# A change to a kernel

A Trainium2 kernel in Tile. Each change is traced through the code before it is run; then its result is given, and at the end why.

## The inputs

From the reference program:

~~~python
D_MODEL = 1024
BATCH = 1
SEQ = 256
DEPTH = 2
HEAD_DIM = 64
DIL_GROUPS = ((128, 1), (512, 4), (2048, 16))
HEADS_PER_DIL_GROUP = 4
N_HEADS_A = HEADS_PER_DIL_GROUP * len(DIL_GROUPS)
N_HEADS_B = 6
N_HEADS_C = 6
N_HEADS = N_HEADS_A + N_HEADS_B + N_HEADS_C
MIX_WIDTH = N_HEADS * HEAD_DIM
WIDTH_A = HEADS_PER_DIL_GROUP * HEAD_DIM
WIDTH_B = N_HEADS_B * HEAD_DIM
WIDTH_C = N_HEADS_C * HEAD_DIM
ROPE_DIM = HEAD_DIM // 4
ROPE_THETA = 500000.0
MOBA_BLOCK = 256
MOBA_TOPK = 3
MOBA_QCHUNK = 32
SB_QBLOCK = 128
D_FF = 4 * D_MODEL
N_BRANCHES = 3
NORM_EPS = 1e-6
IN_COLS = 3 * MIX_WIDTH + N_BRANCHES * D_MODEL
GRID_W = 64
CTX_LEN = 256
MIX_WIDTH_2 = D_MODEL
GROUP_WIDTH = MIX_WIDTH_2 // 2
N_Q_HEADS = GROUP_WIDTH // HEAD_DIM
N_KV_HEADS = N_Q_HEADS // 4
KV_WIDTH = N_KV_HEADS * HEAD_DIM
HYENA_WIDTH = GROUP_WIDTH
HYENA_ORDER = 2
HYENA_SHORT_CONV = 3
HYENA_EMB = 33
HYENA_HIDDEN = 64
HYENA_DECAY_TARGET = 1e-2
HYENA_SHORT_DECAY_PCT = 0.3
Q_BLOCK = 128
def setup_inputs(seed=0):
    out = dict(first_inputs(seed))
    for name, value in second_inputs(seed + 1).items():
        if name != "x":
            out[name + "_2"] = value
    return out
def setup_inputs(seed=0):
    import zlib
    import numpy as np
    out = dict(_drawn_inputs(seed))
    spreads = {}
    factors = {'glob_q_norm_2': 8.0,
     'glob_k_norm_2': 8.0,
     'hy_conv_b_2': 2.932,
     'win_q_norm_2': 8.0,
     'win_k_norm_2': 8.0,
     'win_sink_2': 8.0,
     'nat_q_norm_2': 8.0,
     'nat_k_norm_2': 8.0,
     'nat_rpb_2': 36.111}
    for name, (base, spread) in spreads.items():
        noise = np.random.default_rng([zlib.crc32(name.encode()), seed]).standard_normal(out[name].shape)
        drawn = base * np.exp(spread * noise) if base else spread * noise
        out[name] = jnp.asarray(drawn.astype(out[name].dtype))
    for name, factor in factors.items():
        out[name] = (out[name] * factor).astype(out[name].dtype)
    return out
~~~

## The kernel

This version passes the check below. Parts that the changes do not touch are left out, as marked.

~~~python
import functools
import math
from contextlib import ExitStack
import numpy as np
import concourse.bass as bass
import concourse.tile as tile
from concourse import mybir
F32 = mybir.dt.float32
F32R = mybir.dt.float32r
AF = mybir.ActivationFunctionType
ALU = mybir.AluOpType
PSUM = bass.MemoryType.PSUM
P = 128
T = 256
D = 1024
NCH = D // P
EPS = 1e-6
NEG = -1e30
# ... lines 19 to 27 left out
def _consts1():
# ... lines 29 to 32 left out
    add = lambda m: np.where(m, 0.0, NEG).astype(np.float32)
# ... lines 34 to 38 left out
    rc, rs = _rope1()
    kk = np.arange(P)
    tri = -(kk[:, None] >= kk[None, :]).astype(np.float32)
    parts = {
# ... lines 43 to 60 left out
QK_ORDER = QK_A + QK_B + QK_C
GATE_ORDER = [b * 8 + 2 * i + j for i in range(4) for b in range(3) for j in range(2)]
HYPOS = 33
PERM = np.concatenate([np.arange(64) + 64 * h for p in range(4) for h in (p, p + 4)])
def _consts2():
    t = np.arange(T)
    row, col = (t // 64).astype(np.float32), (t % 64).astype(np.float32)
# ... lines 68 to 74 left out
    blk = np.zeros((P, P), np.float32)
    blk[:64, :64] = blk[64:, 64:] = 1.0 / 64
    q, k = np.arange(T)[:, None], np.arange(T)[None, :]
    band = np.where(np.abs(q - k) <= 128, 0.0, NEG).astype(np.float32)
    return {"blk": np.concatenate([blk, np.ones((P, P), np.float32)], 1), "rope2": np.concatenate([c, s], 1),
            "band": np.concatenate([band[:P], band[P:]], 1)}
def _hyena_consts():
# ... lines 82 to 96 left out
    sh = t + 0.5
# ... lines 98 to 110 left out
SHUF1 = [i ^ 1 for i in range(32)]
# ... lines 112 to 117 left out
def _layout(inputs):
    a = {k: np.asarray(v) for k, v in inputs.items()}
    out = {}
    fm = lambda x: x.T.reshape(NCH, P, -1).transpose(1, 0, 2)
    out["x"], out["ctx"] = fm(a["x"][0]), fm(a["ctx_2"][0])
    qk, vv, gt, oo, uu, dd = [], [], [], [], [], []
    for l in range(2):
        w = a["w_in"][l]
        cols = np.concatenate([np.arange(P) + (0 if t == "q" else 1536) + P * i for t, i in QK_ORDER])
        qk.append(_fm_tiles(w[:, cols]))
        vv.append(_tm_tiles(w[:, 3072:4608], 384))
        cols = np.concatenate([np.arange(P) + 4608 + P * i for i in GATE_ORDER])
# ... lines 130 to 136 left out
    col = lambda v: v.reshape(-1, P).T
# ... lines 138 to 140 left out
    at = lambda names, sizes: dict(zip(names, np.cumsum((0,) + sizes)))
    off = at(("aq", "ak", "av", "hu", "ag", "hg"), (512, 128, 128, 1536, 512, 512))
    r = lambda t, n, p=False: off[t] + (PERM if p else np.arange(n))
    cols = np.concatenate([r("hu", 1536), r("ak", 256), r("aq", 512, True), r("ag", 512, True), r("hg", 512)])
    out["w2e"] = _fm_tiles(w[0][:, cols])
    off = at(("wq", "wk", "wv", "nq", "nk", "nv", "wg", "ng"), (512, 128, 128, 512, 512, 512, 512, 512))
    cols = np.concatenate([r("wk", 256), r("nk", 512), r("wq", 512, True), r("nq", 512), r("wg", 512, True), r("ng", 512)])
    out["w2o"] = _fm_tiles(w[1][:, cols])
    out["w2v"] = _tm_tiles(w[1][:, r("nv", 512)], T, 4)
    rows = np.concatenate([PERM, np.arange(512) + 512])
    out["wo2"] = np.stack([_fm_tiles(a["w_out_2"][l][rows]) for l in range(2)])
# ... lines 152 to 174 left out
    bias = np.where(ok[None], a["nat_rpb_2"][0][:, ri, ci], np.float32(NEG))
# ... lines 176 to 178 left out
class _K:
    NU = {"u": 36, "v": 16}
    def __init__(self, tc, ctx, ins):
        self.tc, self.nc, self.ins = tc, tc.nc, ins
        pool = lambda n, **kw: ctx.enter_context(tc.tile_pool(name=n, bufs=1, **kw))
        self.res, self.wp, self.up, self.tp = pool("res"), pool("w"), pool("u"), pool("t")
        self.ps = pool("ps", space=PSUM)
        self.log_table, self.tanhs = None, []
        self.pending, self.rate = [], 1
        self.flows, self.tail = [], None
    def psum(self, tag="mm"):
        return self.ps.tile([P, 512], F32, name="ps_" + tag, tag=tag, bufs={"mm": 3, "s": 2, "n": 1, "t": 1, "o": 1}[tag])
    def u(self, name, dtype=F32, tag="u"):
        return self.up.tile([P, 512], dtype, name=name, tag=tag, bufs=self.NU[tag])
# ... lines 193 to 195 left out
    def t2(self, name, dtype=F32, tag="q"):
        return self.tp.tile([P, 512], dtype, name=name, tag="t2" + tag, bufs={"a": 8, "q": 4, "h": 4}[tag])
    def t1(self, name, cols=T, tag="q"):
        if cols != T:
            return self.tp.tile([P, cols], F32, name=name, tag=f"t{cols}", bufs=24)
        return self.tp.tile([P, T], F32, name=name, tag="t1" + tag, bufs={"a": 2, "q": 4}[tag])
    def tmp(self, name, cols):
        return self.t1(name) if cols == T else self.t2(name)
    def load(self, src, name="c", tag="u"):
        t = self.u(name, tag=tag)
        t = t[:src.shape[0], :src.shape[1]]
        self.nc.sync.dma_start(t, src)
        return t
# ... lines 209 to 213 left out
    def table(self, after=(), name="natural_log_exp_and_others"):
        return self.behind(self.nc.scalar.preload_act_table_set(name), after)
    def split(self, hi, lo, v):
        self.nc.scalar.copy(hi, v)
        self.nc.vector.tensor_sub(lo, v, hi)
    def raw(self, src, n=1024):
        t = self.wp.tile([P, 1024], F32, name="raw", tag="raw", bufs=5)
        self.nc.sync.dma_start(t[:, :n], src)
        return t[:, :n]
    def weights(self, src, n=1024):
        raw = self.raw(src, n)
        hi = self.wp.tile([P, 1024], F32R, name="hi", tag="hi", bufs=3)
        lo = self.wp.tile([P, 1024], F32R, name="lo", tag="lo", bufs=3)
        self.split(hi[:, :n], lo[:, :n], raw)
        for _ in range(self.rate):
            if self.pending:
                self.pending.pop(0)()
        return hi, lo
    def pause(self, n=1):
        while n and self.flows:
            if next(self.flows[0], self) is self:
                self.flows.pop(0)
            else:
                n -= 1
    def drain(self, n=100):
        for flow in self.flows[:n]:
            for _ in flow:
                pass
        self.flows = self.flows[n:]
    def settle(self):
        if self.tail:
            fn, self.tail = self.tail, None
            fn()
    def mm3(self, out, w, x, start, stop):
        mm = self.nc.tensor.matmul
        (wh, wl), (xh, xl) = w, x
        mm(out, wh, xh, start=start, stop=False)
        mm(out, wh, xl, start=False, stop=False)
        mm(out, wl, xh, start=False, stop=stop)
    def fm(self, *args):
        _run(self.fmg(*args))
    def fmg(self, out, w, at, acts, start=True, stop=True):
        hi, lo = w
        n = len(acts)
        for c in range(n):
            s = slice((at + c) * P, (at + c + 1) * P)
            self.mm3(out, (hi[:, s], lo[:, s]), acts[c], start and c == 0, stop and c == n - 1)
            if c % 4 == 3:
                yield
    def tm(self, srcs, n, h, emit):
        acc = [self.psum() for _ in range(2)]
        for c2, src in enumerate(srcs):
            hi, lo = self.weights(src, 2 * n)
            for t, p in enumerate(acc):
                s = slice(t * P, (t + 1) * P)
                for c in (2 * c2, 2 * c2 + 1):
                    cs = slice((c % 2) * n, (c % 2 + 1) * n)
                    xh, xl = h[c]
                    self.mm3(p[:, :n], (xh[:, s], xl[:, s]), (hi[:, cs], lo[:, cs]), c == 0, c == NCH - 1)
                yield
        for t, p in enumerate(acc):
            emit(t, p[:, :n])
    def rsqrt(self, r, v, t):
        nc = self.nc
        self.last_ln = nc.scalar.activation(r, v, AF.Ln, bias=self.eps[:v.shape[0]])
        if self.log_table:
            self.behind(self.last_ln, [self.log_table])
        nc.scalar.activation(r, r, AF.Exp, scale=-0.5)
        nc.vector.scalar_tensor_tensor(t, v, EPS, r, op0=ALU.add, op1=ALU.mult)
        nc.vector.scalar_tensor_tensor(t, t, -0.5, r, op0=ALU.mult, op1=ALU.mult)
        nc.vector.scalar_tensor_tensor(r, t, 1.5, r, op0=ALU.add, op1=ALU.mult)
    def acc(self):
        return _Squares(self)
    def rstd(self, acc):
        p = self.psum("n")
        acc.mean(p[:, :T])
        r = self.tp.tile([P, T], F32, name="rstd", tag="rstd", bufs=3)
        self.rsqrt(r, p[:, :T], self.t1("nt"))
        return r
    def sigmoids(self, pairs):
# ... lines 294 to 296 left out
        self.table(done)
    def exp(self, *args, **kw):
        self.last_exp = self.nc.scalar.activation(*args, **kw)
    def exp_rows(self, sb, mn, scale, src=None):
        ls = self.t1("ls", 1)
        self.exp(sb, sb if src is None else src, AF.Exp, scale=scale, bias=mn, accum_out=ls)
        return ls
class _Squares:
    def __init__(self, k):
        self.k, self.sum = k, k.tp.tile([P, T], F32, name="acc", tag="acc", bufs=2)
    def add(self, c, x, g=1.0):
# ... lines 308 to 311 left out
        sq = self.k.tp.tile([P, T], F32, name="sq", tag="sq", bufs=2)
        nc.scalar.activation(sq, x, AF.Square, scale=g)
        if c == NCH - 1:
            self.last = sq
        else:
            nc.gpsimd.tensor_add(self.sum, self.sum, sq)
    def mean(self, p):
        for i, a in enumerate((self.sum, self.last)):
            self.k.nc.tensor.matmul(p, self.k.mean, a, start=i == 0, stop=i == 1)
    def mean_tok(self, p, t):
        for i, a in enumerate((self.sum, self.last)):
            self.k.nc.tensor.matmul(p, a[:, t * P:(t + 1) * P], self.k.mean[:, :2], start=i == 0, stop=i == 1)
def _run(pieces):
    for _ in pieces:
        pass
def _flow(parts):
    tail = None
    for part in parts:
        while True:
            try:
                next(part)
            except StopIteration as e:
                if tail:
                    tail()
                tail = e.value
                break
            if tail:
                tail()
                tail = None
            yield
    if tail:
        tail()
def _bc(ap, n):
    return ap[:, None, :].to_broadcast([P, n, ap.shape[-1]])
def _v3(t):
    return t.rearrange("p (a b) -> p a b", b=T)
# ... lines 348 to 353 stand in the diff
    def gx(c, gi):
        g = g1[:, gi * 8 + c:gi * 8 + c + 1]
        hi, lo = k.pair("h")
        nc.scalar.activation(hi, x[c], AF.Copy, scale=g)
        nc.vector.scalar_tensor_tensor(lo, x[c], g, hi, op0=ALU.mult, op1=ALU.subtract)
        return hi, lo
    h = [gx(c, 2 * layers[0]) for c in range(NCH)]
    acc = None
    for l in layers:
        rstd = rtok = None
        qkt, vt, oT = {}, {}, []
        ct = [k.load(ins["c1"][:, 256 + 512 * i:768 + 512 * i], "c1") for i in range(5)]
        ropec, ropes = ct[0][:, :T], ct[0][:, T:]
        maska = (ct[1][:, :384], (ct[2], ct[3][:, :T]))
        maskb = (ct[1][:, 384:], (ct[3][:, T:],))
        maskc, tri = ct[4][:, :384], ct[4][:, 384:]
        def rstd_tok():
            p = k.psum("n")
            for t in range(2):
                acc.mean_tok(p[:, 2 * t:2 * t + 2], t)
            r = k.t1("rtok", 4)
            k.rsqrt(r, p[:, :4], k.t1("ntok", 4))
            return r
        def qk_block(b, rope):
            nonlocal rstd, rtok, acc
            p = k.psum()
            for f in range(2):
                yield from k.fmg(p[:, f * T:(f + 1) * T], first.pop() if first else k.weights(ins["wqk"][l, 2 * b + f]), 0, h)
            if acc is None:
                acc = k.acc()
                for c in range(NCH):
                    acc.add(c, x[c])
# ... lines 386 to 388 left out
            if rope:
                qs, sh = k.t2("qs"), k.t2("sh")
                nc.vector.tensor_tensor(_v3(qs), _v3(p), _bc(rstd, 2), op=ALU.mult)
                nc.vector.stream_shuffle(sh, qs, SHUF8)
                nc.vector.tensor_tensor(_v3(sh), _v3(sh), _bc(ropes, 2), op=ALU.mult)
                nc.vector.tensor_tensor(_v3(qs), _v3(qs), _bc(ropec, 2), op=ALU.mult)
                nc.vector.tensor_add(out, qs, sh)
            else:
                nc.vector.tensor_tensor(_v3(out), _v3(p), _bc(rstd, 2), op=ALU.mult)
            for f in range(2):
                qkt[QK_ORDER[2 * b + f]] = out[:, f * T:(f + 1) * T]
        def v_group(n):
# ... lines 401 to 404 left out
            yield from k.tm([ins["wv"][l, n, i] for i in range(4)], 384, h, emit)
        def pv(o, heads, pT, start, stop):
            for t in range(2):
                for half in range(2):
                    n, off = divmod(heads[half], 6)
                    out, p = (o[_half(half), P * t:T], pT[half][:, T * t:T * t + T - P * t])
                    nc.tensor.matmul(out, vt[n, t][:, off * 64:off * 64 + 64], p, start=start and t == 0, stop=stop and t == 1)
        def softmax_pair(hs, masks):
            ng = len(hs[0])
            prob = []
            for qt in range(2):
                nk = (qt + 1) * P
                sbs = [[k.t2("sb", tag="a")] + ([k.t1("sb", tag="a")] if ng * nk > 512 else []) for _ in range(2)]
                prev = [1e30, 1e30]
                per = 512 // nk
                for i, g in enumerate(range(0, ng, per)):
                    n = min(ng - g, per)
                    sp = [k.psum("s") for _ in range(2)]
                    for j in range(n):
                        for half in range(2):
                            hd, ps = hs[half][g + j], _half(half)
                            nc.tensor.matmul(sp[half][:, j * nk:(j + 1) * nk], qkt["q", hd // 2][ps, qt * P:(qt + 1) * P],
                                             qkt["k", hd // 2][ps, :nk], start=True, stop=True)
                    mask = masks[1][i] if qt else masks[0]
                    for half in range(2):
                        mn = k.t1("mn", 1)
                        nc.vector.tensor_tensor_reduce(out=sbs[half][i][:, :n * nk], in0=sp[half][:, :n * nk], in1=mask, scale=-0.125,
                                                       scalar=prev[half], op0=ALU.add, op1=ALU.min, accum_out=mn)
                        prev[half] = mn
                    if g + per < ng:
                        k.pause(PA[0])
                for half in range(2):
                    sb = [s[:, :min(512, ng * nk - 512 * i)] for i, s in enumerate(sbs[half])]
                    ls = [k.exp_rows(s, prev[half], -1.0) for s in sb]
                    if len(sb) > 1:
                        nc.vector.tensor_add(ls[0], ls[0], ls[1])
                    nc.vector.reciprocal(ls[0], ls[0])
                    for s in sb:
                        nc.vector.tensor_scalar(s, s, ls[0], None, op0=ALU.mult)
                    prob.append(sb)
                k.settle()
                k.pause(PA[1 + qt])
            o = k.psum("o")
            for g in range(ng):
                pT = []
                for half in range(2):
                    tp = k.psum("tn"[half])
                    p0, p1 = prob[half], prob[2 + half]
                    nc.tensor.transpose(tp[:, :P], p0[0][:, g * P:(g + 1) * P], k.ident)
# ... lines 454 to 460 left out
            def tail():
                pv(o, [hs[half][ng - 1] for half in range(2)], pT, ng == 1, True)
                output(o)
            k.tail = tail
        def stick_pair(hds):
# ... lines 466 to 491 left out
            def tail():
                o = k.psum("o")
                pv(o, hds, aa, True, True)
                output(o)
# ... lines 496 to 500 left out
        gates = {}
        def gate(b):
            p = k.psum()
            for f in range(2):
                yield from k.fmg(p[:, f * T:(f + 1) * T], k.weights(ins["wg"][l, 2 * b + f]), 0, h)
            gt = k.u("gt")
            nc.vector.tensor_tensor(_v3(gt), _v3(p), _bc(rstd, 2), op=ALU.mult)
            gates[b % 3, b // 3] = gt
        _run(_flow([qk_block(b, True) for b in range(6)] + [v_group(0), v_group(1)]))
        k.flows = [_flow([qk_block(b, True) for b in range(6, 9)] + [v_group(2)])]
        for p in range(2):
            softmax_pair([[g * 4 + 2 * p + half for g in range(3)] for half in range(2)], maska)
        k.drain()
        k.flows = [_flow([qk_block(b, False) for b in range(9, 12)] + [v_group(3)])]
        for p in range(6, 9):
            softmax_pair([[2 * p], [2 * p + 1]], maskb)
        k.drain()
        k.flows = [_flow([gate(b) for b in range(12)])]
# ... lines 519 to 521 left out
        k.drain()
# ... lines 523 to 529 left out
        for b in range(4):
            ws = [k.weights(ins["wo"][l, 2 * b + f]) for f in range(2)]
# ... lines 532 to 602 left out
    if fill:
# ... lines 604 to 612 left out
        hx = modulate(k, x, lambda c: gg[:, c:c + 1], lambda c: k.ada[:, 0, c, 0:1], rr, 2)
    def finish():
        for c in range(NCH):
            nc.vector.scalar_tensor_tensor(x[c], x[c], g1[:, 32 + c:33 + c], rf, op0=ALU.mult, op1=ALU.mult)
# ... lines 617 to 619 left out
def ada(k):
    nc, ins, g2 = k.nc, k.ins, k.g2
    sc = k.res.tile([P, NCH, 2], F32, name="sc")
# ... lines 623 to 630 left out
    for i, group in enumerate(groups):
        ps = k.psum("o")
# ... lines 633 to 641 left out
        tp = k.psum("o")
# ... lines 643 to 657 left out
def hyena_spectra(k, spec):
    nc, ins = k.nc, k.ins
# ... lines 660 to 663 left out
        ps = k.psum("s")
# ... lines 665 to 685 left out
        raw = k.raw(ins["hft"][:, 512 * t:512 * t + 512], 512)
        hi, lo = k.u("fth", F32R), k.u("ftl", F32R)
# ... lines 688 to 693 left out
    dec = [k.load(ins["dec"][:, 512 * i:512 * i + 512], "dec") for i in range(3)]
    yield
    for o in range(2):
        w3 = [k.load(ins["hw3"][:, 512 * (2 * o + d):512 * (2 * o + d) + 512], "w3") for d in range(2)]
        skip = k.load(ins["skip"][:, 512 * o:512 * o + 512], "skip")
        f = {}
        sq = k.t2("fsq", tag="h")
        for t in range(2):
            for d in range(2):
                ps = k.psum("s")
# ... lines 704 to 706 left out
                if (d, t) == (0, 0):
                    nc.scalar.activation(sq, f[d, t], AF.Square)
                else:
                    s2 = k.t2("fs2", tag="h")
                    nc.scalar.activation(s2, f[d, t], AF.Square)
                    nc.gpsimd.tensor_add(sq, sq, s2)
                yield
        ps = k.psum("s")
        nc.tensor.matmul(ps, k.ones, sq, start=True, stop=True)
        r = k.u("fr")
        k.rsqrt(r, ps, k.t2("fn", tag="h"))
        yield
        for i, op in enumerate((ALU.add, ALU.subtract)):
            eo = []
            for t in range(2):
                v = k.t2("fv", tag="h")
                hi, lo = k.u("fh", F32R), k.u("fl", F32R)
                nc.vector.tensor_tensor(v, f[0, t], f[1, t], op=op)
                k.split(hi, lo, v)
                eo.append((hi, lo))
                yield
            for m in range(2):
                ps = k.psum("s")
                for t in range(2):
                    s = slice(P * (2 * i + m), P * (2 * i + m) + P)
                    k.mm3(ps, (ft[t][0][:, s], ft[t][1][:, s]), eo[t], t == 0, t == 1)
                sp = k.t2("sp", tag="h")
                nc.vector.tensor_mul(sp, ps, r)
                if i == 0:
                    nc.gpsimd.tensor_add(sp, sp, skip)
                nc.sync.dma_start(spec[o][:, 2 * i + m, :], sp)
                if i + m == 0:
                    ny = k.t2("Ny", tag="h")
                    nc.gpsimd.tensor_copy(ny, sp)
                    ps = k.psum("s")
# ... lines 742 to 746 left out
                    nc.sync.dma_start(spec[o][:, 4, :], ny)
                yield
def context(k):
    nc, ins = k.nc, k.ins
    cx = []
    for c in range(0, NCH, 2):
        t = k.u("cx")
        nc.sync.dma_start(_v3(t), ins["ctx"][:, c:c + 2])
        cx += [t[:, :T], t[:, T:]]
    return cx
def modulate(k, xs, scale, shift, r, rate=0):
    nc = k.nc
    h = [k.pair("h") for _ in range(NCH)]
    def chunk(c):
        hi, lo = h[c]
        t = k.t1("mt")
        nc.vector.scalar_tensor_tensor(t, xs[c], scale(c), r, op0=ALU.mult, op1=ALU.mult)
        nc.scalar.activation(hi, t, AF.Identity, bias=shift(c))
        nc.vector.scalar_tensor_tensor(lo, t, shift(c), hi, op0=ALU.add, op1=ALU.subtract)
    assert not k.pending
    if rate:
        k.rate = rate
        k.pending += [functools.partial(chunk, c) for c in range(NCH)]
    else:
        for c in range(NCH):
            chunk(c)
    return h
def modnorm(k, xs, l, j, rate=0):
    acc = k.acc()
    for c in range(NCH):
        acc.add(c, xs[c])
    adc = lambda which: lambda c: k.ada[:, l, 8 * which + c, j:j + 1]
    return modulate(k, xs, adc(1), adc(0), k.rstd(acc), rate)
def block2(k, x, spec):
    nc, ins, g2 = k.nc, k.ins, k.g2
    adc = lambda l, which, c, j: k.ada[:, l, 8 * which + c, j:j + 1]
    gcol = {n: 16 + i for i, n in enumerate(("gq", "gk", "wq", "wk", "nq", "nk"))}
    sink, cwo = 22, 30
    g8 = k.res.tile([P, 22], F32, name="g8")
    nc.vector.tensor_scalar(g8, g2[:, :22], 0.125, None, op0=ALU.mult)
    nsink = k.res.tile([P, 8], F32, name="nsink")
    nc.vector.tensor_scalar(nsink, g2[:, sink:sink + 8], -1.0, None, op0=ALU.mult)
    rope2 = k.load(ins["rope2"], "rope2")
    rc, rs = rope2[:, :T], rope2[:, T:]
    def proj(src, b, hs):
        ws = [k.weights(src[2 * b + f]) for f in range(2)]
        out = []
# ... lines 794 to 819 stand in the diff
        nc.vector.scalar_tensor_tensor(out, out, 1.0, p, op0=ALU.add, op1=ALU.mult)
        return [out[:, :T], out[:, T:]]
# ... lines 822 to 837 stand in the diff
            for a in keys:
                n = a.shape[-1]
                for half in range(2):
                    ps = _half(half)
                    nc.tensor.matmul(sps[half][:, at:at + n], q[ps, t * P:(t + 1) * P], a[ps], start=True, stop=True)
                at += n
            for half, sp in enumerate(sps):
                sb = k.t2("p", tag="a")
                mn = k.t1("mn", 1)
                nc.vector.tensor_reduce(mn, sp[:, n0:nk], mybir.AxisListType.X, ALU.max, negate=True)
                if sc is not None:
                    nc.vector.tensor_tensor(mn, mn, nsink[:, sc + half:sc + half + 1], op=ALU.min)
                if mask:
                    m2 = k.t1("mn", 1)
                    nc.vector.tensor_tensor_reduce(out=sb[:, :n0], in0=sp[:, :n0], in1=mask[half][:, t * T:t * T + n0], scale=-1.0,
                                                   scalar=mn, op0=ALU.add, op1=ALU.min, accum_out=m2)
                    mn = m2
                ls = k.exp_rows(sb[:, n0:nk], mn, 1.0, sp[:, n0:nk])
                if mask:
                    l2 = k.exp_rows(sb[:, :n0], mn, -1.0)
                    nc.vector.tensor_add(ls, ls, l2)
                if sc is not None:
                    es = k.t1("es", 1)
                    nc.scalar.activation(es, g2[:, sink + sc + half:sink + sc + half + 1], AF.Exp, bias=mn)
# ... lines 862 to 895 stand in the diff
        raw = k.raw(ins["hgi"])
# ... lines 897 to 921 stand in the diff
                ch = 2 * b + f
                w = lambda i: g2[:, cwo + 4 * ch + i:cwo + 4 * ch + i + 1]
                a, q = dst[:, f * T:(f + 1) * T], p[:, f * T:(f + 1) * T]
# ... lines 925 to 1023 stand in the diff
            for t in range(2):
                for c in range(NCH):
                    hi, lo = ws[c // 4]
                    cs = slice((c % 4) * T, (c % 4 + 1) * T)
# ... lines 1028 to 1047 stand in the diff
        k = _K(tc, ctx, ins)
        k.table()
        k.g1 = k.res.tile([P, 40], F32, name="g1")
        first = [k.weights(ins["wqk"][0, 0])]
        nc.scalar.dma_start(k.g1, ins["g1"])
        x = [k.res.tile([P, T], F32, name=f"x{c}") for c in range(NCH)]
        for c in range(NCH):
            (nc.scalar if c % 2 else nc.sync).dma_start(x[c], ins["x"][:, c])
        im = k.res.tile([P, 2 * P], F32, name="im")
        nc.scalar.dma_start(im, ins["c1"][:, :2 * P])
        k.ident, k.mean = im[:, :P], im[:, P:]
        k.neg1 = k.res.tile([P, P], F32, name="neg1")
        nc.gpsimd.memset(k.neg1, -1.0)
        k.eps = k.res.tile([P, 1], F32, name="eps")
        nc.gpsimd.memset(k.eps, EPS)
        bo = k.res.tile([P, 2 * P], F32, name="bo")
        k.g2 = k.res.tile([P, 78], F32, name="g2")
        k.blk, k.ones = bo[:, :P], bo[:, P:]
        dp = ctx.enter_context(tc.tile_pool(name="dp", bufs=1, space=bass.MemoryType.DRAM))
        spec = [dp.tile([P, 5, 512], F32, name=f"spec{o}") for o in range(2)]
        steps, more = ada(k), hyena_spectra(k, spec)
        calls = 0
        def rest():
            yield from steps
            k.hc = modnorm(k, context(k), 0, 1, 1)
        def fill(l, at):
            nonlocal calls
            if at == 0:
                if l == 0:
                    nc.sync.dma_start(bo, ins["blk"])
                    nc.sync.dma_start(k.g2, ins["g2"])
                return next(steps) if l == 0 else []
            if at == 1:
# ... lines 1081 to 1085 left out
            if (l, at) == (1, 3):
                _run(left)
                _run(more)
                next(b2)
        left, b2 = rest(), block2(k, x, spec)
        hx = None
        if stop & 3:
            hx = block1(k, x, first, [l for l in range(2) if stop >> l & 1], fill if stop & 4 else None)
        if stop & 4:
# ... lines 1095 to 1098 left out
            for _ in range(1):
                try:
                    b2.send(hx)
                except StopIteration:
                    pass
        for c in range(NCH):
            nc.scalar.dma_start(out[:, c], x[c])
def kernel(**inputs):
    import concourse.bacc as bacc
    from concourse.bass_utils import run_bass_kernel_spmd
    arrays = _layout(inputs)
    nc = bacc.Bacc("TRN2", target_bir_lowering=False, num_devices=1)
    ins = {n: nc.dram_tensor(n, a.shape, mybir.dt.from_np(a.dtype), kind="ExternalInput").ap() for n, a in arrays.items()}
    out = nc.dram_tensor("out_0_dram", (P, NCH, T), F32, kind="ExternalOutput").ap()
# ... lines 1113 to 1117 left out
~~~

## The check

Each version is built for the chip and then run in the instruction-level simulator with its race detector on. The run must end, and the outputs must be finite and agree with the reference within bounds. A version can fail by a data race, a semaphore race, a deadlock, NaN or inf, wrong values, a read of memory that it has not written, or a refusal by the build. The simulator fills memory that was never written with NaN and refuses most reads of bytes that still belong to an earlier tile. Tile gives a tile its slot at its first write; tiles of one tag take their slots in the order in which the code first writes them, while other ready work may be reordered; a deadlock over slots is found when the kernel is built.

## Change 1, to the kernel above

~~~diff
--- before.py
+++ after.py
@@ -348,6 +348,7 @@
 def _half(half):
     return slice(half * 64, half * 64 + 64)
 PA = [1, 1, 2, 1, 3, 1]
+PB = [1, 2, 1, 2, 1]
 def block1(k, x, first, layers=(0, 1), fill=None):
     nc, ins = k.nc, k.ins
     g1 = k.g1
@@ -794,26 +795,28 @@
         for h in hs:
             p = k.psum()
             for f in range(2):
-                k.fm(p[:, f * T:(f + 1) * T], ws[f], 0, h)
+                yield from k.fmg(p[:, f * T:(f + 1) * T], ws[f], 0, h)
             out.append(p)
         return out
     def qknorm(p, n, g, rope, eighth, out):
         sq = k.tmp("qsq", n)
         nc.scalar.activation(sq, p, AF.Square)
-        mp = k.psum("n")
-        nc.tensor.matmul(mp[:, :n], k.blk, sq, start=True, stop=True)
-        r = k.tmp("qr", n)
-        k.rsqrt(r, mp[:, :n], k.tmp("qn", n))
-        gc = (g8 if eighth else g2)[:, gcol[g]:gcol[g] + 1]
-        if not rope:
-            nc.vector.scalar_tensor_tensor(out, p, gc, r, op0=ALU.mult, op1=ALU.mult)
-            return
-        sh = k.tmp("qsh", n)
-        nc.vector.scalar_tensor_tensor(r, p, gc, r, op0=ALU.mult, op1=ALU.mult)
-        nc.vector.stream_shuffle(sh, r, SHUF1)
-        nc.vector.tensor_tensor(_v3(sh), _v3(sh), _bc(rs, n // T), op=ALU.mult)
-        nc.vector.tensor_tensor(_v3(r), _v3(r), _bc(rc, n // T), op=ALU.mult)
-        nc.vector.tensor_add(out, r, sh)
+        def later():
+            mp = k.psum("n")
+            nc.tensor.matmul(mp[:, :n], k.blk, sq, start=True, stop=True)
+            r = k.tmp("qr", n)
+            k.rsqrt(r, mp[:, :n], k.tmp("qn", n))
+            gc = (g8 if eighth else g2)[:, gcol[g]:gcol[g] + 1]
+            if not rope:
+                nc.vector.scalar_tensor_tensor(out, p, gc, r, op0=ALU.mult, op1=ALU.mult)
+                return
+            sh = k.tmp("qsh", n)
+            nc.vector.scalar_tensor_tensor(r, p, gc, r, op0=ALU.mult, op1=ALU.mult)
+            nc.vector.stream_shuffle(sh, r, SHUF1)
+            nc.vector.tensor_tensor(_v3(sh), _v3(sh), _bc(rs, n // T), op=ALU.mult)
+            nc.vector.tensor_tensor(_v3(r), _v3(r), _bc(rc, n // T), op=ALU.mult)
+            nc.vector.tensor_add(out, r, sh)
+        return later
     def silu2(p, tanh):
         out = k.u("sg")
         k.tanhs.append(k.behind(nc.scalar.activation(out, p, AF.Tanh, scale=0.5), [tanh]))
@@ -822,16 +825,18 @@
     def values(p):
         vf, out = k.t1("vf"), k.u("vt")
         nc.scalar.copy(vf, p)
-        tp = k.psum("n")
-        for t in range(2):
-            nc.tensor.transpose(tp[:, t * P:(t + 1) * P], vf[:, t * P:(t + 1) * P], k.ident)
-        nc.scalar.copy(out[:, :T], tp[:, :T])
-        return [out[:, :P], out[:, P:T]]
-    def attend(o, q, keys, vs, mask=None, sc=None):
+        def later():
+            tp = k.psum("n")
+            for t in range(2):
+                nc.tensor.transpose(tp[:, t * P:(t + 1) * P], vf[:, t * P:(t + 1) * P], k.ident)
+            nc.scalar.copy(out[:, :T], tp[:, :T])
+        return [out[:, :P], out[:, P:T]], later
+    def attend(out, q, keys, vs, mask=None, sc=None):
         nk = sum(a.shape[-1] for a in keys)
         n0 = keys[0].shape[-1] if mask else 0
         nt = nk // P
         pT = [[k.t2("pT", tag="a") for _ in range(nt // 2)] for _ in range(2)]
+        prob = []
         for t in range(2):
             sps = [k.psum("s") for _ in range(2)]
             at = 0
@@ -862,34 +867,42 @@
                     nc.vector.tensor_add(ls, ls, es)
                 nc.vector.reciprocal(ls, ls)
                 nc.vector.tensor_scalar(sb[:, :nk], sb[:, :nk], ls, None, op0=ALU.mult)
+                prob.append(sb)
+            if t == 0:
+                k.settle()
+            k.pause(PB[t])
+        for t in range(2):
+            for half in range(2):
                 tp = k.psum("t")
                 for i in range(nt):
-                    nc.tensor.transpose(tp[:, i * P:(i + 1) * P], sb[:, i * P:(i + 1) * P], k.ident)
+                    nc.tensor.transpose(tp[:, i * P:(i + 1) * P], prob[2 * t + half][:, i * P:(i + 1) * P], k.ident)
                 for i in range(nt // 2):
                     nc.scalar.copy(_v3(pT[half][i])[:, :, t * P:(t + 1) * P], tp[:, i * T:(i + 1) * T].rearrange("p (a b) -> p a b", b=P))
-        for i in range(nt):
-            for half in range(2):
-                nc.tensor.matmul(o[_half(half), :T], vs[half][i][:, :64], _v3(pT[half][i // 2])[:, i % 2, :], start=i == 0, stop=i == nt - 1)
+                k.pause(PB[2])
+        def tail():
+            o = k.psum("o")
+            for i in range(nt):
+                for half in range(2):
+                    nc.tensor.matmul(o[_half(half), :T], vs[half][i][:, :64], _v3(pT[half][i // 2])[:, i % 2, :], start=i == 0, stop=i == nt - 1)
+            nc.scalar.copy(out, o[:, :T])
+        k.tail = tail
     def attend_pairs(fn, out, start=0, stop=2):
         for i in range(start, stop):
             os_ = k.u("os", tag="v")
             for f in range(2):
-                o = k.psum("o")
-                fn(o, 2 * i + f)
-                nc.scalar.copy(os_[:, f * T:(f + 1) * T], o[:, :T])
                 out.append(os_[:, f * T:(f + 1) * T])
+                fn(out[-1], 2 * i + f)
     def gated(o, sg, out):
         y = k.t1("y")
         nc.vector.scalar_tensor_tensor(y, sg, 0.5, o, op0=ALU.mult, op1=ALU.mult)
         hi, lo = k.pair("y")
         k.split(hi, lo, y)
         out.append((hi, lo))
-    def project_out(l, y, j, xx, at=0):
-        n = len(y)
+    def project_out(y, j, xx):
         for c in range(NCH):
             p = k.psum()
-            k.fm(p[:, :T], k.weights(ins["wo2"][l, c, :, at * P:(at + n) * P], n * P), 0, y)
-            nc.vector.scalar_tensor_tensor(xx[c], p[:, :T], adc(l, 2, c, j), xx[c], op0=ALU.mult, op1=ALU.add)
+            k.fm(p[:, :T], k.weights(ins["wo2"][0, c]), 0, y)
+            nc.vector.scalar_tensor_tensor(xx[c], p[:, :T], adc(0, 2, c, j), xx[c], op0=ALU.mult, op1=ALU.add)
     def tables():
         fw, gi = (k.u("fwh", F32R), k.u("fwl", F32R)), [(k.u("gih", F32R), k.u("gil", F32R)) for _ in range(2)]
         k.split(*fw, k.raw(ins["hfw"], 512))
@@ -897,25 +910,22 @@
         for i in range(2):
             k.split(*gi[i], raw[:, 512 * i:512 * i + 512])
         return fw, gi
-    vs, qs, sg, os_ = [], [[], []], [[], []], [[], []]
-    hx, finish = (yield) or (None, None)
-    kt = k.u("kall")
-    hs = [k.hc, hx or modnorm(k, x, 0, 0)]
-    for s in range(2):
-        p, = proj(ins["w2e"], 6, hs[s:s + 1])
-        qknorm(p[:, :T], T, "gk", s == 1, False, kt[:, s * T:(s + 1) * T])
-        vs += values(p[:, T:])
-        for b in range(2):
-            p, = proj(ins["w2e"], 7 + b, hs[s:s + 1])
-            q = k.u("q")
-            qknorm(p, 512, "gq", s == 1, True, q)
-            qs[s] += [q[:, :T], q[:, T:]]
-        keys = [kt if s else kt[:, :T]]
-        vh = [[v[:, _half(half)] for v in vs[:4 if s else 2]] for half in range(2)]
-        attend_pairs(lambda o, pr: attend(o, qs[s][pr], keys, vh), os_[s])
-    parts = {}
+    vs, qs, os_, kt, parts = [None, None], [[], []], [[], []], k.u("kall"), {}
+    def kv(s):
+        p, = yield from proj(ins["w2e"], 6, hs[s:s + 1])
+        vs[s], values_ = values(p[:, T:])
+        norm = qknorm(p[:, :T], T, "gk", s == 1, False, kt[:, s * T:(s + 1) * T])
+        def later():
+            values_()
+            norm()
+        return later
+    def query(s, b):
+        p, = yield from proj(ins["w2e"], 7 + b, hs[s:s + 1])
+        q = k.u("q")
+        qs[s] += [q[:, :T], q[:, T:]]
+        return qknorm(p, 512, "gq", s == 1, True, q)
     def hyena_in(b):
-        for s, p in enumerate(proj(ins["w2e"], b, hs)):
+        for s, p in enumerate((yield from proj(ins["w2e"], b, hs))):
             dst = k.u("part")
             parts[s, b // 2, b % 2] = dst
             for f in range(2):
@@ -925,99 +935,126 @@
                 nc.scalar.activation(a, q, AF.Identity, scale=w(1), bias=w(3))
                 nc.vector.scalar_tensor_tensor(a[:, 1:], q[:, :T - 1], w(0), a[:, 1:], op0=ALU.mult, op1=ALU.add)
                 nc.vector.scalar_tensor_tensor(a[:, :T - 1], q[:, 1:], w(2), a[:, :T - 1], op0=ALU.mult, op1=ALU.add)
-    def hyena_conv(s, o):
-        Ae, Ao, Be, Bo, Ny = sp[o]
-        sides = []
-        for op in (ALU.add, ALU.subtract):
-            e = k.t2("he", tag="h")
+    class Conv:
+        def __init__(self, s, o):
+            self.s, self.o = s, o
+        def front(self):
+            self.sides = []
+            for half, op in enumerate((ALU.add, ALU.subtract)):
+                e = k.t2("he", tag="h")
+                for i in range(2):
+                    z = _v3(parts[self.s, self.o, i])
+                    nc.vector.tensor_tensor(e[:, i * T:(i + 1) * T].rearrange("p (a b) -> p a b", a=2), z[:, :, :P], z[:, :, 255:127:-1], op=op)
+                tp = k.psum("tn"[half])
+                for c in range(4):
+                    nc.tensor.transpose(tp[:, c * P:(c + 1) * P], e[:, c * P:(c + 1) * P], k.ident)
+                eh, el = k.u("eh", F32R, "v"), k.u("el", F32R, "v")
+                k.split(eh, el, tp)
+                self.sides.append((eh, el))
+        def middle(self):
+            Ae, Ao, Be, Bo, Ny = sp[self.o]
+            self.Y = []
+            for cols, ms in ((((0, 0), (1, 2)), (Ae, Be, Ny)), (((1, 3), (0, 1)), (Ao, Bo, Ao))):
+                zp = []
+                for side, col in cols:
+                    q = k.psum("s")
+                    w = slice(P * col, P * col + P)
+                    k.mm3(q, (fw[0][:, w], fw[1][:, w]), self.sides[side], True, True)
+                    zp.append(q)
+                for m0, m1, op in ((ms[0], ms[1], ALU.subtract), (ms[1], ms[2], ALU.add)):
+                    t0, t1 = k.t2("h0", tag="h"), k.t2("h1", tag="h")
+                    nc.vector.tensor_mul(t0, zp[0], m0)
+                    nc.vector.tensor_mul(t1, zp[1], m1)
+                    nc.vector.tensor_tensor(t0, t0, t1, op=op)
+                    yh, yl = k.u("Yh", F32R, "v"), k.u("Yl", F32R, "v")
+                    k.split(yh, yl, t0)
+                    self.Y.append((yh, yl))
+                k.pause(PB[3])
+        def back(self):
+            s, o = self.s, self.o
             for i in range(2):
-                z = _v3(parts[s, o, i])
-                nc.vector.tensor_tensor(e[:, i * T:(i + 1) * T].rearrange("p (a b) -> p a b", a=2), z[:, :, :P], z[:, :, 255:127:-1], op=op)
-            tp = k.psum("t")
-            for c in range(4):
-                nc.tensor.transpose(tp[:, c * P:(c + 1) * P], e[:, c * P:(c + 1) * P], k.ident)
-            eh, el = k.u("eh", F32R, "v"), k.u("el", F32R, "v")
-            k.split(eh, el, tp)
-            sides.append((eh, el))
-        Y = []
-        for cols, ms in ((((0, 0), (1, 2)), (Ae, Be, Ny)), (((1, 3), (0, 1)), (Ao, Bo, Ao))):
-            zp = []
-            for side, col in cols:
-                q = k.psum("s")
-                w = slice(P * col, P * col + P)
-                k.mm3(q, (fw[0][:, w], fw[1][:, w]), sides[side], True, True)
-                zp.append(q)
-            for m0, m1, op in ((ms[0], ms[1], ALU.subtract), (ms[1], ms[2], ALU.add)):
-                t0, t1 = k.t2("h0", tag="h"), k.t2("h1", tag="h")
-                nc.vector.tensor_mul(t0, zp[0], m0)
-                nc.vector.tensor_mul(t1, zp[1], m1)
-                nc.vector.tensor_tensor(t0, t0, t1, op=op)
-                yh, yl = k.u("Yh", F32R, "v"), k.u("Yl", F32R, "v")
-                k.split(yh, yl, t0)
-                Y.append((yh, yl))
-        for i in range(2):
-            out = k.psum("o")
-            for c in (2 * i, 2 * i + 1):
-                w = slice(c * P, c * P + P)
-                for n, (yh, yl) in enumerate(Y):
-                    gh, gl = gi[n // 2]
-                    g = slice(T * (n % 2), T * (n % 2) + T)
-                    k.mm3(out[:, (c % 2) * T:(c % 2) * T + T], (yh[:, w], yl[:, w]), (gh[:, g], gl[:, g]), n == 0, n == 3)
-            nc.vector.tensor_mul(parts[s, o + 1, i], out, parts[s, o + 1, i])
-    if finish:
-        finish()
-    tanh = k.table([k.last_ln], "exp_and_others")
-    for b in range(4):
-        hyena_in(b)
+                out = k.psum("o")
+                for c in (2 * i, 2 * i + 1):
+                    w = slice(c * P, c * P + P)
+                    for n, (yh, yl) in enumerate(self.Y):
+                        gh, gl = gi[n // 2]
+                        g = slice(T * (n % 2), T * (n % 2) + T)
+                        k.mm3(out[:, (c % 2) * T:(c % 2) * T + T], (yh[:, w], yl[:, w]), (gh[:, g], gl[:, g]), n == 0, n == 3)
+                nc.vector.tensor_mul(parts[s, o + 1, i], out, parts[s, o + 1, i])
+    hx, finish = (yield) or (None, None)
+    hs = [k.hc, hx or modnorm(k, x, 0, 0)]
+    _run(_flow([kv(0)] + [query(0, b) for b in range(2)]))
+    k.flows = [_flow([kv(1)] + [query(1, b) for b in range(2)])]
+    for s in range(2):
+        if s:
+            k.drain(1)
+            if finish:
+                finish()
+            tanh = k.table([k.last_ln], "exp_and_others")
+            k.flows.append(_flow([hyena_in(b) for b in range(4)]))
+        keys = [kt if s else kt[:, :T]]
+        v = vs[0] + vs[1] if s else vs[0]
+        vh = [[a[:, _half(half)] for a in v] for half in range(2)]
+        attend_pairs(lambda o, pr: attend(o, qs[s][pr], keys, vh), os_[s])
+    k.pause()
+    k.settle()
+    k.drain()
     fw, gi = tables()
     sp = []
-    for o in range(2):
-        sp.append([k.load(spec[o][:, i, :], "spec") for i in range(5)])
-        for s in (1, 0):
-            hyena_conv(s, o)
-        if o == 0:
-            for b in (4, 5):
-                hyena_in(b)
-    ys = [[], []]
-    for b in range(4):
-        for s, p in enumerate(proj(ins["w2e"], 9 + b, hs)):
+    def spectra(o):
+        ts = [k.t2("spec", tag="a") for _ in range(5)]
+        for i, t in enumerate(ts):
+            nc.sync.dma_start(t, spec[o][:, i, :])
+        sp.append(ts)
+    def gates(b):
+        for s, p in enumerate((yield from proj(ins["w2e"], 9 + b, hs))):
             for f, g in enumerate(silu2(p, tanh)):
                 gated(os_[s][2 * b + f] if b < 2 else parts[s, 2, b - 2][:, f * T:(f + 1) * T], g, ys[s])
+    ys = [[], []]
+    convs = [Conv(s, o) for o in range(2) for s in (1, 0)]
+    k.flows = [_flow([hyena_in(b) for b in (4, 5)])]
+    spectra(0)
+    for i, conv in enumerate(convs):
+        if i == 2:
+            k.drain()
+            spectra(1)
+            k.flows = [_flow([gates(b) for b in range(1)])]
+        conv.front()
+        if i:
+            convs[i - 1].back()
+        k.pause(PB[4])
+        conv.middle()
+    k.drain()
+    convs[-1].back()
+    _run(_flow([gates(b) for b in range(1, 4)]))
     k.log_table = k.table(k.tanhs)
     cx = context(k)
-    project_out(0, ys[1], 0, x)
+    project_out(ys[1], 0, x)
     hx = modnorm(k, x, 1, 0, 1)
-    project_out(0, ys[0], 1, cx)
+    project_out(ys[0], 1, cx)
     hs = [modnorm(k, cx, 1, 1, 2), hx]
     band = k.load(ins["band"], "band")
     kw, vw = k.u("kw"), [None, None]
     q, sg, os_, kn, vn = {}, [], [], {}, {}
     def queries(b, g, eighth):
-        p, = proj(ins["w2o"], b, [hx])
+        p, = yield from proj(ins["w2o"], b, [hx])
         t = k.u("q")
-        qknorm(p, 512, g, eighth, True, t)
         for f in range(2):
             q[2 * (b - 3) + f] = t[:, f * T:(f + 1) * T]
-    for b in range(2):
-        queries(3 + b, "wq", True)
-    for s, p in enumerate(proj(ins["w2o"], 0, hs)):
-        qknorm(p[:, :T], T, "wk", s == 1, False, kw[:, (1 - s) * T:(2 - s) * T])
-        vw[1 - s] = values(p[:, T:])
-    vw = vw[0] + vw[1]
-    vh = [[v[:, _half(half)] for v in vw] for half in range(2)]
-    attend_pairs(lambda o, pr: attend(o, q[pr], [kw[:, :T], kw[:, T:]], vh, [band, band], 2 * pr), os_)
-    def neighbours(o, pr):
-        bias = [k.load(ins["rpb"][2 * pr + half], "rpb", "v") for half in range(2)]
-        b = pr // 2
-        f = slice((pr % 2) * T, (pr % 2 + 1) * T)
-        at = [(2 * pr + half) % 4 * 64 for half in range(2)]
-        attend(o, q[4 + pr], [kn[b, s][:, f] for s in (1, 0)],
-               [[vn[b, s][:, t * T + a:t * T + a + 64] for s in (1, 0) for t in range(2)] for a in at], bias)
-    for b in range(2):
-        for s, p in enumerate(proj(ins["w2o"], 1 + b, hs)):
+        return qknorm(p, 512, g, eighth, True, t)
+    def window():
+        todo = []
+        for s, p in enumerate((yield from proj(ins["w2o"], 0, hs))):
+            vw[1 - s], values_ = values(p[:, T:])
+            todo += [values_, qknorm(p[:, :T], T, "wk", s == 1, False, kw[:, (1 - s) * T:(2 - s) * T])]
+        return lambda: [f() for f in todo[::2] + todo[1::2]]
+    def near_keys(b):
+        todo = []
+        for s, p in enumerate((yield from proj(ins["w2o"], 1 + b, hs))):
             kn[b, s] = k.u("kn")
-            qknorm(p, 512, "nk", False, False, kn[b, s])
-        queries(5 + b, "nq", False)
+            todo.append(qknorm(p, 512, "nk", False, False, kn[b, s]))
+        return lambda: [f() for f in todo]
+    def near_values(b):
         ws = [k.weights(ins["w2v"][b, i]) for i in range(2)]
         for s in range(2):
             p = k.psum()
@@ -1028,20 +1065,45 @@
                     xh, xl = hs[s][c]
                     ts = slice(t * P, (t + 1) * P)
                     k.mm3(p[:, t * T:(t + 1) * T], (xh[:, ts], xl[:, ts]), (hi[:, cs], lo[:, cs]), c == 0, c == NCH - 1)
+                    if c % 4 == 3:
+                        yield
             vn[b, s] = k.u("vn")
             nc.scalar.copy(vn[b, s], p)
-        if b == 0:
-            attend_pairs(neighbours, os_, 0, 1)
-    tanh = k.table([k.last_ln], "exp_and_others")
-    attend_pairs(neighbours, os_, 1, 2)
-    for b in range(4):
-        p, = proj(ins["w2o"], 7 + b, [hx])
-        sg += silu2(p, tanh)
-    for at in (0, 4):
+    def near(b):
+        return _flow([near_keys(b), queries(5 + b, "nq", False), near_values(b)])
+    def neighbours(o, pr):
+        bias = [k.load(ins["rpb"][2 * pr + half], "rpb", "v") for half in range(2)]
+        b = pr // 2
+        f = slice((pr % 2) * T, (pr % 2 + 1) * T)
+        at = [(2 * pr + half) % 4 * 64 for half in range(2)]
+        attend(o, q[4 + pr], [kn[b, s][:, f] for s in (1, 0)],
+               [[vn[b, s][:, t * T + a:t * T + a + 64] for s in (1, 0) for t in range(2)] for a in at], bias)
+    def gate(b):
+        p, = yield from proj(ins["w2o"], 7 + b, [hx])
+        sg.extend(silu2(p, tanh))
+    def project(at):
         y = []
         for c in range(at, at + 4):
             gated(os_[c], sg[c], y)
-        project_out(1, y, 0, x, at)
+        for c in range(NCH):
+            p = k.psum()
+            yield from k.fmg(p[:, :T], k.weights(ins["wo2"][1, c, :, at * P:(at + 4) * P], 4 * P), 0, y)
+            nc.vector.scalar_tensor_tensor(x[c], p[:, :T], adc(1, 2, c, 0), x[c], op0=ALU.mult, op1=ALU.add)
+    _run(_flow([queries(3 + b, "wq", True) for b in range(2)] + [window()]))
+    vh = [[v[:, _half(half)] for v in vw[0] + vw[1]] for half in range(2)]
+    k.flows = [near(0)]
+    attend_pairs(lambda o, pr: attend(o, q[pr], [kw[:, :T], kw[:, T:]], vh, [band, band], 2 * pr), os_)
+    k.drain()
+    k.flows = [near(1)]
+    attend_pairs(neighbours, os_, 0, 1)
+    k.drain()
+    tanh = k.table([k.last_ln], "exp_and_others")
+    k.flows = [_flow([gate(b) for b in range(4)] + [project(0)])]
+    attend_pairs(neighbours, os_, 1, 2)
+    k.pause(2)
+    k.settle()
+    k.drain()
+    _run(project(4))
 def _program(tc, ins, out, stop=7):
     nc = tc.nc
     with ExitStack() as ctx:
~~~

### Trace

1. The diff, hunk by hunk.
 - `PB` is added, five integers.
 - `proj` becomes a generator. `qknorm` and `values` split into an immediate part and a returned `later`, touching tags t1q and t2q and PSUM "n".
 - `attend` collects `prob` (t2a), transposes after both query tiles through PSUM "t", and leaves the PV product in `k.tail` (PSUM "o").
 - `project_out` is fixed to layer 0.
 - `kv`, `query`, `hyena_in`, `Conv`, `gates`, `queries`, `window`, `near*`, `gate` and `project` become flows.
 - The spectra move from tag u to t2a.

2. Does every generator get consumed as one? The `proj` callers are `kv`, `query`, `hyena_in`, `gates`, `queries`, `window`, `near_keys` and `gate`, and all use `yield from`. `_flow` takes `e.value` as the tail, runs it after the next part's first yield, and runs the last by `if tail: tail()`. `hyena_in`, `gates` and `gate` return None, which is skipped. `PB` is indexed 0 to 4, so its length suffices. `hs`, `fw`, `gi`, `sp`, `ys` and `tanh` are closure names set before the first resume that reads them.

3. PSUM "mm" has 3 slots.
 - `near_keys` holds p0 and p1 for its tail. `queries` opens a third p, yields after four chunks, and the tail then releases the two. Three fit.
 - `window` follows `queries(4)`: that p is pending when window's p0 opens, and the tail runs at its first yield, before p1.
 - `attend` and `Conv` use only s, t, n and o, so a flow paused in mid-accumulation is not blocked by them for "mm".
 - The two halves of a p accumulate one after the other. The Trainium skill's PSUM page says a `first_mm` clears bits, not data, over the bank, so a finished left half keeps its sums.

4. t1q has 4 slots. In `window`, vf0, qsq0, vf1 and qsq1 fill all four before any `later` runs. Does norm0 then starve for `qr`? The order is `todo[::2] + todo[1::2]`: both value transposes first, releasing vf0 and vf1, then norm0 takes `qr` and `qn` there. norm1 follows after qsq0, qr0 and qn0 go. No cycle. No `mt` write falls between, because the 8 pending chunks at rate 2 leave in the four `weights` calls of the two `queries`. In `kv(0)`, vf and qsq are held while `query(0,0)` issues four `mt` tiles. Two slots remain for them, and the transposes need vf and the slot of PSUM "n", not those `mt` tiles.

5. t2q has 4 slots. `near_keys` holds two qsq; without rope each norm adds qr and qn, reaching four, and norm1 waits on norm0's release. A rope norm uses qsq, qr, qn and qsh, four. The preceding tail always runs before the next part's own qsq. This fits exactly.

6. t2a has 8 slots. With nt = 4 an attend writes sb four times, then four pT.
 - The next attend's sb take the slots of the previous sb, whose transposes are already issued.
 - `if t == 0: k.settle()` issues the tail that frees the old pT before the new pT are first written, after both query tiles.
 - The first attend with nt = 2 needs less.
 - `spectra(0)` comes after `k.settle()`, five tiles. `spectra(1)` comes at i == 2, after `convs[1].middle()`, the last reader of the first five. No wait points backward.

7. Tag v has 16 slots; does the Conv pipeline exceed it? `os_` holds four until the gates. Front of conv i writes four (eh, el per side) while conv i-1 still holds eight (Yh, Yl, four of each): 4 + 4 + 8 = 16. Then `convs[i - 1].back()` is issued before `conv.middle()` writes eight more. The eh/el of conv i-1 were consumed in its own middle. The peak is exactly 16 and each release is already issued. In layer 1, four `os_` plus a few `rpb` tiles are far below.

8. Conv data order. The order is (1,0), (0,0), (1,1), (0,1).
 - At i = 1, `convs[0].back()` multiplies parts[1,1], written by hyena_in 2 and 3 and drained before `tables()`.
 - At i = 2, front reads parts[1,1], already updated at i = 1; hyena_in 4 and 5 are drained there too. `convs[1].back()` then updates parts[0,1].
 - At i = 3, front reads that, and `convs[2].back()` updates parts[1,2]. The last back follows the loop.
 - `gates(0)` alone runs in the loop and reads `os_[s][0..1]`; gates 2 and 3, which read parts[s,2], come after. `ys` keeps its order b = 0..3.
 - Front uses "t" and "n"; neither hyena_in nor gates uses "n".

9. Is `hx` complete, and x untouched, when `finish` rescales x? Eight chunks at rate 2 leave during the four `weights` of `kv(0)` and `query(0,0)`. `finish()` follows `k.drain(1)`, later in program order, and `kv(1)`, the first reader of hx, is resumed after the eight chunks. Sound.

10. Attention operands. `_run(_flow([kv(0)] + ...))` completes kt[:, :T], vs[0] and qs[0] before attend s = 0. `k.drain(1)` completes kt[:, T:], vs[1] and qs[1] before s = 1; an already popped flow makes it a no-op. A deferred tail holds `out`, `vs` and `pT` as locals of its own `attend` call, so later rebinding of `keys`, `vh` or `s` does not reach it. `os_` is first written in the tail; the last of layer 0 is settled before `gates`.

11. Layer 1. near(0) gives kn[0], q[4], q[5] and vn[0], drained before pr 0 and 1. near(1) gives q[6], q[7] and is drained before pr 2 and 3. `project(0)` in the flow reads os_[0..3]; the window's last tail was settled in the first neighbour attend, and all four `gate` parts precede it. `project(4)` follows `k.settle()` and `k.drain()`. Its weight columns `at * P:(at + 4) * P` match four y chunks.

12. Activation tables. The first `tanh` table is placed after `drain(1)`, so `query(1,1)`'s Ln precedes it and no Ln comes until `k.log_table`. The second comes after near(1) is drained, with only Exp and Tanh left. The Trainium skill's ScalarE page puts both exp and tanh in `exp_and_others`. This closes.

13. Tag u has 36 slots. In the convolution phase rope2, part, six tables and a few sg need fewer slots than before, because spec left. `pair` and the end of block1 (its last settle) are in left-out lines; `pair` demand keeps the old order and totals.

14. Weighing. No fault was found. The riskiest new access is tag v at exactly 16 of 16 in the Conv pipeline, closed by `convs[i - 1].back()` standing before `conv.middle()`. Next is t1q in `window`, closed by `todo[::2] + todo[1::2]`. The forecast is a pass, with a slot deadlock as the leftover risk.

Verdict before the run: it passes the check (chance of passing: 84 in 100).

### Result

The version passed the check.

## Why change 1 passed

A near version deadlocked:

~~~text
DeadlockException: Deadlock detected!
Tile ps_n_15142 (needed by I-15143, InstMatmult from kernel.py::831) is waiting for a slot of tag 'n' of pool 'ps' (bufs=1); all of that tag's slots are held by ps_n_15132.
Tile hi_15488 (needed by I-15490, InstTensorCopy from kernel.py::217) is waiting for a slot of tag 'hi' (without tag= or offset=, a tile's tag is its name) of pool 'w' (bufs=3); all of that tag's slots are held by hi_15210, hi_15216, hi_15482.
Tile qn_15135 (needed by I-15138, InstTensorScalarPtr from kernel.py::282) is waiting for a slot of tag 't1q' of pool 't' (bufs=4); all of that tag's slots are held by qr_15134, qsq_15130, vf_15122, vf_15127.
[cut]
~~~

From that version to this one:

~~~diff
--- before.py
+++ after.py
@@ -917,6 +917,6 @@
         norm = qknorm(p[:, :T], T, "gk", s == 1, False, kt[:, s * T:(s + 1) * T])
         def later():
+            values_()
             norm()
-            values_()
         return later
     def query(s, b):
@@ -1047,6 +1047,6 @@
         for s, p in enumerate((yield from proj(ins["w2o"], 0, hs))):
             vw[1 - s], values_ = values(p[:, T:])
-            todo += [qknorm(p[:, :T], T, "wk", s == 1, False, kw[:, (1 - s) * T:(2 - s) * T]), values_]
-        return lambda: [f() for f in todo]
+            todo += [values_, qknorm(p[:, :T], T, "wk", s == 1, False, kw[:, (1 - s) * T:(2 - s) * T])]
+        return lambda: [f() for f in todo[::2] + todo[1::2]]
     def near_keys(b):
         todo = []
~~~

The place most likely to break is `window`. Its two `values` calls and two `qknorm` calls write vf, qsq, vf, qsq under tag t1q, which has `"q": 4` slots, before any deferred part runs. The order in `return lambda: [f() for f in todo[::2] + todo[1::2]]`, with `values_` first in each pair, keeps it right: both `values_` parts read and free the vf tiles before a norm asks for `qr` and `qn`.

The near version ran norm, values, norm, values. Its message shows the cycle. `qn_15135` waits for t1q, held by `qr_15134`, `qsq_15130`, `vf_15122` and `vf_15127`; the first qsq is absent, so `qr` likely took its slot. A vf is freed by its transposes, here into `ps_n_15142`, which waits for the single slot of tag 'n'. `ps_n_15132` holds that slot, likely the first norm's mean, still to be read by the instruction that writes `qn`. Two vf tiles held at once point to `window`. The `hi_15488` wait is likely a consequence.

The deciding rule, from the code, the text of the check and the message, is that slots of a tag are claimed in code order, so no later transpose can claim the 'n' slot first.

The trace in hindsight. The forecast was right. Step 4 decided it: it counted "vf0, qsq0, vf1 and qsq1 fill all four" and closed it with `todo[::2] + todo[1::2]`, the line the near version lacked. It asked about `qr`; the message shows `qn` as the tile that starves. Step 14 ranked this place second, after tag v, whose 4 + 4 + 8 = 16 recounts correctly. One label in step 1 is false: `Conv` does not become a flow, since it is a plain class whose `front`, `middle` and `back` hold no `yield` and run as ordinary calls; nothing later in the trace rests on that label. Step 13 rested on left-out lines for `pair`, and step 12 relies on `behind`, also left out. The pass settles the slot doubts of steps 3 to 7 and 13 for this build; it settles nothing about the chip.

To carry over. When work is split into an immediate part and a deferred one, count the slots held by the immediate parts and check that the deferred parts that free them are issued before those that claim more, including across a second single-slot tag.
